# A change to a kernel

A Trainium2 kernel in raw Bass. Each change is traced through the code before it is run; then its result is given, and at the end why.

## The inputs

From the reference program:

~~~python
D_MODEL = 1024
BATCH = 1
SEQ = 1024
DEPTH = 1
DEC_BATCH = 1
DEC_SEQ = 32
PAST_LEN = 128
CHUNK = 64
HEAD_DIM = 64
D_CONV = D_MODEL // 2
CONV_W = 3
SWA_HEADS = 8
SWA_KV = 2
WINDOW = 128
DSA_HEADS = 8
DSA_KV = 2
TOPK_MAX = 256
IDX_HEADS = 4
IDX_DIM = 64
QBLK = 128
D_FF = 2816
FFN_CONV_W = 3
EPS = 1e-6
NEG = -1e30
SCALE = HEAD_DIM ** -0.5
IDX_SCALE = IDX_DIM ** -0.5
SPLIT_SIZES = [D_CONV, D_CONV, D_CONV,
               SWA_HEADS * HEAD_DIM, SWA_KV * HEAD_DIM, SWA_KV * HEAD_DIM,
               DSA_HEADS * HEAD_DIM, DSA_KV * HEAD_DIM, DSA_KV * HEAD_DIM,
               IDX_HEADS * IDX_DIM, IDX_DIM, IDX_HEADS,
               D_MODEL, D_MODEL, D_MODEL]
SPLIT_POINTS = [int(v) for v in np.cumsum(SPLIT_SIZES)[:-1]]
P_IN = int(sum(SPLIT_SIZES))
kernel_name = 'hybrid_streaming_encoder_step'
_drawn_inputs = setup_inputs
def setup_inputs(seed: int = 0) -> dict:
    key = jax.random.key(seed)
    ks = jax.random.split(key, 24)
    def nrm(k, shape, scale):
        return jax.random.normal(k, shape, jnp.float32) * scale
    swa_cache = min(WINDOW, PAST_LEN)
    return {
        'x_prompt': nrm(ks[0], (BATCH, SEQ, D_MODEL), 1.0),
        'x_sample': nrm(ks[1], (DEC_BATCH, DEC_SEQ, D_MODEL), 1.0),
        'state_conv_a': nrm(ks[2], (DEPTH, DEC_BATCH, CONV_W - 1, D_CONV), 0.5),
        'cache_swa_k': nrm(ks[3], (DEPTH, DEC_BATCH, swa_cache, SWA_KV, HEAD_DIM), 1.0),
        'cache_swa_v': nrm(ks[4], (DEPTH, DEC_BATCH, swa_cache, SWA_KV, HEAD_DIM), 1.0),
        'cache_dsa_k': nrm(ks[5], (DEPTH, DEC_BATCH, PAST_LEN, DSA_KV, HEAD_DIM), 1.0),
        'cache_dsa_v': nrm(ks[6], (DEPTH, DEC_BATCH, PAST_LEN, DSA_KV, HEAD_DIM), 1.0),
        'cache_idx_k': nrm(ks[7], (DEPTH, DEC_BATCH, PAST_LEN, IDX_DIM), 1.0),
        'state_ffn_conv': nrm(ks[8], (DEPTH, DEC_BATCH, FFN_CONV_W - 1, D_FF), 1.0),
        'norm_mix': 1.0 + nrm(ks[9], (DEPTH, D_MODEL), 0.1),
        'w_in': nrm(ks[10], (DEPTH, D_MODEL, P_IN), D_MODEL ** -0.5),
        'conv_a': nrm(ks[11], (DEPTH, CONV_W, D_CONV), 0.5),
        'w_a_out': nrm(ks[12], (DEPTH, D_CONV, D_MODEL), D_CONV ** -0.5),
        'attn_sinks': nrm(ks[13], (DEPTH, SWA_HEADS), 0.5),
        'w_swa_o': nrm(ks[14], (DEPTH, SWA_HEADS * HEAD_DIM, D_MODEL), (SWA_HEADS * HEAD_DIM) ** -0.5),
        'w_dsa_o': nrm(ks[15], (DEPTH, DSA_HEADS * HEAD_DIM, D_MODEL), (DSA_HEADS * HEAD_DIM) ** -0.5),
        'w_out': nrm(ks[16], (DEPTH, D_MODEL, D_MODEL), D_MODEL ** -0.5),
        'norm_ffn': 1.0 + nrm(ks[17], (DEPTH, D_MODEL), 0.1),
        'w_gate': nrm(ks[18], (DEPTH, D_MODEL, D_FF), D_MODEL ** -0.5),
        'w_up': nrm(ks[19], (DEPTH, D_MODEL, D_FF), D_MODEL ** -0.5),
        'conv_ffn': nrm(ks[20], (DEPTH, FFN_CONV_W, D_FF), 0.5),
        'w_down': nrm(ks[21], (DEPTH, D_FF, D_MODEL), D_FF ** -0.5),
        'norm_final': 1.0 + nrm(ks[22], (D_MODEL,), 0.1),
    }
def setup_inputs(seed=0):
    import zlib
    import numpy as np
    out = dict(_drawn_inputs(seed))
    spreads = {}
    factors = {'attn_sinks': 45.146}
    for name, (base, spread) in spreads.items():
        noise = np.random.default_rng([zlib.crc32(name.encode()), seed]).standard_normal(out[name].shape)
        drawn = base * np.exp(spread * noise) if base else spread * noise
        out[name] = __import__('jax').numpy.asarray(drawn.astype(out[name].dtype))
    for name, factor in factors.items():
        out[name] = (out[name] * factor).astype(out[name].dtype)
    return out
~~~

## The kernel

This version passes the check below. Parts that the changes do not touch are left out, as marked.

~~~python
from contextlib import ExitStack, contextmanager
import concourse.bass as bass
from concourse import mybir
ALU = mybir.AluOpType
ACT = mybir.ActivationFunctionType
F32 = mybir.dt.float32
F32R = mybir.dt.float32r
BF16 = mybir.dt.bfloat16
P = 128
D = 1024
KT = D // P
SEQ, DEC = 1024, 32
# ... lines 13 to 16 left out
NT = SEQ // P
D_CONV = 512
CT = D_CONV // P
HD = 64
NH, NKV = 8, 2
NJ = NH // NKV
PAST = 128
CHUNK = 64
TOPK, TOPK_S = 256, (PAST + DEC) // 4
IDXH = 4
# ... lines 27 to 30 left out
NEG = -1e30
TAKEN = -3.0e38
# ... lines 33 to 54 left out
HALF = TOK // 2
# ... lines 56 to 59 left out
DOWN_ORDER = (Q_A11, Q_S1, Q_S2, Q_S4, Q_S3, Q_A12, Q_A22)
# ... lines 61 to 68 left out
SEL = [i for i in range(NT) if (i + 1) * P > TOPK]
SEL_AT = {}
_at = 0
for _i in (7, 5, 6, 3, 4, 2):
    SEL_AT[_i] = _at
    _at += (_i + 1) * P
SEL_COLS = _at
assert sorted(SEL_AT) == SEL
PACKED = SEL_AT[2]
TILES = (0, 1, 3, 4, 5, 6, 7, 2)
LAST_ROUNDS = {3: (1, 1, 1, 1), 4: (1, 1, 1, 1), 5: (2, 2, 2, 2), 6: (2, 2, 2, 2), 7: (3, 3, 2, 0)}
assert sum(map(sum, LAST_ROUNDS.values())) == TOPK // 8
ROUNDS = ((0, 240), (240, 720), (720, TOK))
SPARSE_ORDER = (0, 1, 4, 5, 6, 7, 3, 2)
MM_US = 0.461e-3
FIRST_SLOTS = {(-1, 0): KT, (-1, 1): 3}
def sparse_slots():
    places, weights = list(FIRST_SLOTS), [0] * len(FIRST_SLOTS)
    steps = [2] + [max((i + 2) // 2, 1) for i in TILES for _ in range(NKV * 2)]
    costs = [(3 * (b - a) * MM_US, q) for r, (a, b) in enumerate(ROUNDS)
             for q in range(KT * r, KT * r + KT) for t in range(KT)]
    total = sum(cost for cost, _ in costs[sum(FIRST_SLOTS.values()):])
# ... lines 91 to 96 left out
    scale = total / sum(weights)
    out, at, spent, due = {}, 0, 0.0, 0.0
    for place, weight in zip(places, weights):
        tiles, splits, ended = 0, [], None
        due += weight * scale
        last = place == places[-1]
        while at < len(costs) and ended is None and (
# ... lines 104 to 114 left out
    assert at == len(costs), (at, len(costs))
# ... lines 116 to 123 left out
def units_before(y):
    rest = len(LATE_GATES) * NB * UNITS - sum(EARLY_UNITS)
    return sum(EARLY_UNITS) + rest * max(y, 0) // STEPS_W
# ... lines 127 to 136 left out
class Steps:
    def __init__(self, eng, sem):
        self.eng, self.sem, self.n, self.marked = eng, sem, 0, 0
    def mark(self, instruction):
        instruction.then_inc(self.sem, 1)
        self.n, self.marked = self.n + 1, self.marked + 1
        return instruction
    def wait(self, mark=None):
# ... lines 145 to 153 left out
def build(nc, ins, outs):
    with ExitStack() as ctx:
        def sem(name):
            return ctx.enter_context(nc.semaphore(name))
# ... lines 158 to 186 left out
        O_SUM = place("attn_sum", [P, NJ, TOK], F32, 30)
# ... lines 188 to 228 left out
        U = place("conv_in", [P, TOK + 4], F32, 42, 2 * 4256)
# ... lines 230 to 239 left out
        V_T = place("v_columns", [P, TOK], F32, 38, 8192)
# ... lines 241 to 284 left out
        def keep(name, cols, rows=P):
# ... lines 286 to 296 left out
        WI = keep("idx_w_rows", IDXH * (NT + 1))
# ... lines 298 to 305 left out
        assert base + top <= nc.sbuf_usable_end, (base + top, nc.sbuf_usable_end)
# ... lines 307 to 310 left out
        PS = ctx.enter_context(nc.psum_tensor("ps", [P, 8, BANK], F32))
# ... lines 312 to 323 left out
        rows_t, rows_out = sem("rows_t"), sem("rows_out")
# ... lines 325 to 333 left out
        sink_in, inverse = sem("sink_in"), sem("inverse")
        probs = [sem("probs_ready0"), sem("probs_ready1")]
        piece_done, gate_out, merged = sem("piece_done"), sem("gate_out"), sem("merged")
        masks_out = sem("masks_out")
        pt_done, pt_hi, pt_lo, pv_done = sem("pt_done"), sem("pt_hi"), sem("pt_lo"), sem("pv_done")
        v_hi, v_lo = sem("v_hi"), sem("v_lo")
        o_part, o_sum, o_hi, o_lo = sem("o_part"), sem("o_sum"), sem("o_hi"), sem("o_lo")
        xr_in = [sem(f"xr_in{k}") for k in range(NT // 2 + 1)]
        xr_t, xr_out = sem("xr_t"), sem("xr_out")
        g_hi, g_lo, res_sq, ssq_sum = sem("g_hi"), sem("g_lo"), sem("res_sq"), sem("ssq_sum")
        ss_done, ss_var, ss_pow, ss_rstd, rb_done, rb_ready = (
            sem(n) for n in ("ss_done", "ss_var", "ss_pow", "ss_rstd", "rb_done", "rb_ready"))
        conv_out, silu_done, silu_scaled, f_hi, f_lo = (
# ... lines 347 to 379 left out
        def sparse_gate(r, j):
            a, b = ROUNDS[r]
            if r == 0:
                return GATE0[:, j, :], lambda bank: bank
            if r == 1:
                return GATES[:, 2 * j:2 * j + 2, 0:a], lambda bank: bank.rearrange("p (h n) -> p h n", h=2)
            return GATES[:, j, ROUNDS[1][0]:ROUNDS[1][0] + b - a], lambda bank: bank
# ... lines 387 to 390 left out
        def group(k, rows=P):
# ... lines 392 to 436 left out
        def f_loads(g, t):
            return sum(t < n for n in DOWN_GROUPS[:g + 1])
        def quarter_of(half, part):
            return RAW[:, half, KH * part:KH * (part + 1), :].rearrange("p k n -> p (k n)")
# ... lines 441 to 443 left out
        assert sorted(Y_ORDER) == sorted((*LATE_ROWS, *EARLY_ROWS)) and set(Y_ORDER[:len(LATE_ROWS)]) == set(LATE_ROWS)
# ... lines 445 to 447 left out
        def y_count(i):
            return Y_BY[i], sum(Y_BY[a] == Y_BY[i] for a in Y_ORDER[:Y_ORDER.index(i) + 1])
        def tile_at(buf, j):
            return buf[:, bass.ds(j, 1), :].rearrange("p a (b n) -> p (a b) n", b=NB)
        def pairs(kind, first):
            x, q, o = first
            out = []
            window = kind == "window"
            for i in (NT, *range(NT)) if window else (NT, *TILES):
                sample = i == NT
                for g in range(1 if sample else NKV):
                    for half in range(1 if sample else 2):
                        if sample:
                            n, first_block, blocks = PAST + DEC, 0, 2
                            mask = None if window else MASK_S[:, :]
                            sinks, negative = SINK_S[:, :], NEG_SINK[:, NH:NH + NKV]
                        else:
                            first_block = max(i - 1, 0) if window else 0
                            blocks = i + 1 - first_block
                            n = blocks * P
                            if window and i > 0:
                                mask = MASKW[:, :]
                            elif n <= TOPK:
                                mask = MASK0[:, 2 * P - n:2 * P]
                            else:
                                mask = (MASK if i == TILES[-1] else MASK16)[:, SEL_AT[i]:SEL_AT[i] + n]
                            head = g * NJ + 2 * half
                            sinks, negative = SINK[:, head:head + 2], NEG_SINK[:, head:head + 2]
                        size = 1 if sample else 2
                        chunks = [list(range(a, min(a + size, blocks))) for a in range(0, blocks, size)]
                        out.append(dict(x=x, i=i, g=g, half=half, sample=sample, window=window, n=n,
                                        first=first_block, chunks=chunks, q=q, mask=mask, sinks=sinks, negative=negative, ub=x % 3,
                                        o=o, last=sample or half == 1))
                        x += 1
                        q += len(chunks)
                        o += sample or half == 1
            return out, (x, q, o)
        WINDOW, _next = pairs("window", (0, 0, 0))
        SPARSE, _next = pairs("sparse", _next)
        for kind in (WINDOW, SPARSE):
            for r, pair in enumerate(kind):
                if pair["window"]:
                    pair["at"], pair["ahead"] = (0, 11904 // 4, 14016 // 4)[r % 3], 2
                elif r < 1 + 2 * NKV * TILES.index(5):
                    pair["at"], pair["ahead"] = (0, 10240 // 4, 5120 // 4)[r % 3], 2
                else:
                    pair["at"], pair["ahead"] = 8192 // 4 * ((r + 1) % 2), 1
                former = kind[max(r - (3 if pair["ahead"] == 2 else 2), 0)]
                pair["free"] = former["q"] + len(former["chunks"]) if r >= 3 else 0
# ... lines 497 to 499 left out
        def probs_of(pair, h):
            a = pair["at"] + h * (pair["n"] + (2 if pair["window"] else 0))
# ... lines 502 to 505 left out
        def scores_of(pair, h):
            if pair["window"]:
                return PS[:, 2 * h, 0:pair["n"]]
            return PS[:, 2 * h:2 * h + 2, :].rearrange("p b n -> p (b n)")[:, 0:pair["n"]]
        def sums_bank(pair, g):
            return 6 + g if pair["window"] else 3 if pair["sample"] and g == 1 else 7
        def value_parts(a, b, high):
            parts = V_PARTS[:, a:b, :].rearrange("p t (q d) -> p t q d", d=HD)
            return parts[:, :, 0:4:3, :] if high else parts[:, :, 1:3, :]
        def attn_rows(buf, pair, g):
            n = DEC if pair["sample"] else P
            return buf[HD * g:HD * (g + 1), :, pair["i"] * P:pair["i"] * P + n]
        def attn_bank(pair, g, rows_of_group):
            r, n = HD * rows_of_group, DEC if pair["sample"] else P
            return PS[r:r + HD, sums_bank(pair, g), 0:NJ * n].rearrange("p (j t) -> p j t", j=NJ)
        def parts_before(pair):
            return pair["o"] if pair["window"] else pair["o"] - 1
        def groups_of(pair):
            return range(NKV) if pair["sample"] else [pair["g"]]
        X_BATCHES = [(0, 2), (2, 4), (4, 6), (6, NT + 1)]
        R_IDX_C, R_IDX_W, R_IDX_K = 0, 1, 2
        R_B_C, R_B_V = 5, 7
        R_C_C, R_C_V = 10, 14
        TRIPLES = [(0, 4), (4, 8), (8, 9)]
        K_LAST = [(NT - 1, NT + 1)]
        SCORED = [NT, SEL[3], SEL[0], SEL[5], SEL[1], SEL[2], SEL[4]]
# ... lines 532 to 538 left out
        def _(sp):
# ... lines 540 to 564 left out
            def plain(k, src, tiles=KT, to=RAW):
                half = tiles // 2
                return [(to[:, k, 0:half, :], src[:, 0:half]), (to[:, k, half:tiles, :], src[:, half:tiles])]
# ... lines 568 to 571 left out
            load(1, [(RAW[:, 1, a:a + 4, 0:HD + IDXH], w_in[:, a:a + 4, C_KI:C_KI + HD + IDXH]) for a in (0, 4)])
# ... lines 573 to 627 left out
            sp.wait_ge(s_done, 2 * (len(WINDOW) + len(SPARSE)))
# ... lines 629 to 650 left out
            def load_quarters(f, half):
                if f == 1:
                    sp.wait_ge(lo_ready, J_FFN + half)
                else:
                    sp.wait_ge(sums_ready, sums_before(f))
                    sp.wait_ge(q_lo_ready, products_before(f - 1) + Q_A12 + 1 if half == 0 else products_before(f))
                for dst, src in plain(half, columns(w_u if half else w_g, f * P)):
                    sp.dma_start(dst, src).then_inc(quarter_in[half], 16)
# ... lines 659 to 670 left out
            def load_halved(g, t):
# ... lines 672 to 679 left out
                for a, half in enumerate(to):
                    sp.dma_start(half, F_OUT[f, :, a * HALF:(a + 1) * HALF]).then_inc(f_in[t], 16)
            def load_pair(m):
# ... lines 683 to 686 left out
                for half in range(2):
                    if p == 0:
                        sp.wait_ge(lo_ready, J_DOWN[g - 1] + KT - 2 + half)
# ... lines 690 to 757 left out
        def _(pool):
            step = Steps(pool, pool_step)
# ... lines 760 to 762 left out
            step.wait()
# ... lines 764 to 769 left out
            def half(rows):
# ... lines 771 to 793 left out
            for n in range(1, J_B + 1):
                split(0, n // 2, n % 2, tiles=tiles_of(n))
                if n == J_A + 8:
                    pool.wait_ge(rows_out, R_IDX_K + 3)
# ... lines 798 to 810 left out
            pool.wait_ge(rows_out, R_B_V + 3)
# ... lines 812 to 830 left out
            def late_gate(q):
# ... lines 832 to 836 left out
                step.wait()
                nc.gpsimd.tensor_tensor(acc, acc, gate, ALU.add).then_inc(taken[w % 2] if p == NB - 1 else merged, 1)
# ... lines 839 to 861 left out
            def add(j):
                pool.wait_ge(taken[1], J_GB // 2 + j + 1)
                acc = tile_at(MACC, j)
                nc.gpsimd.tensor_tensor(acc, acc, tokens(T1[:, 0:TOK]), ALU.add).then_inc(merged, 1)
# ... lines 866 to 878 left out
            pool.wait_ge(rows_out, R_C_V + 3)
# ... lines 880 to 908 left out
            def weight_sums(f, part):
                n = sums_before(f)
                if part == 0:
                    for half in range(2):
                        pool.wait_ge(quarter_in[half], 32 * f)
                    pool.wait_ge(sums_ready, n)
                    pool.wait_ge(q_lo_ready, products_before(f - 1) + Q_S1 + 1)
                    nc.gpsimd.tensor_tensor(S1[:, :], A21, A22, ALU.add).then_inc(sums_ready, 1)
# ... lines 917 to 927 left out
            def pair_sums(m):
# ... lines 929 to 936 left out
                nc.gpsimd.tensor_tensor(DSUM[Q_S1][:, :], a21, a22, ALU.add).then_inc(pair_sum, 1)
# ... lines 938 to 956 left out
            for f in range(1, FT):
# ... lines 958 to 966 left out
                gate, sample = U[:, 2 + HALF:2 + SEQ], U[:, SEQ + 4:TOK + 4]
                nc.gpsimd.tensor_tensor(gate, gate, T3[:, HALF:SEQ], ALU.mult)
                nc.gpsimd.tensor_tensor(sample, sample, T3[:, SEQ:TOK], ALU.mult).then_inc(conv_ready, 1)
# ... lines 970 to 988 left out
        def _(pe):
# ... lines 990 to 1047 left out
            def idx_rows(m):
                a, b = TRIPLES[m]
                pe.wait_ge(rows_out, R_IDX_K + m - 1)
# ... lines 1051 to 1054 left out
            def idx_score(c):
                i, h = SCORED[c // IDXH], c % IDXH
                n = (i + 1) * P if i < NT else PAST + DEC
                if c == 0:
                    pe.wait_ge(rows_out, R_IDX_W + 1)
# ... lines 1060 to 1074 left out
            for m in range(3 * CT):
# ... lines 1076 to 1078 left out
                if m == 4:
                    scores[7] = lambda: (pe.wait_ge(idx_relu, len(SCORED) * IDXH), idx_rows(0))
# ... lines 1081 to 1138 left out
            def row_group(r, src, a, b):
                pe.wait_ge(rows_out, r - 1)
# ... lines 1141 to 1144 left out
            def attention_jobs(n0, side, r_c, k_tiles):
                def cached():
                    pe.wait_ge(side_in[side], 32)
                    pe.wait_ge(rows_out, r_c)
# ... lines 1149 to 1159 left out
                values = [group_of(r_v + m, V_T, a, b) for m, (a, b) in enumerate(TRIPLES)]
                project(n0, 2, 0, H_HI, H_LO, between=dict(zip((0, 1, 5), values)))
# ... lines 1162 to 1165 left out
                pe.wait_ge(rows_out, r_v + 3)
# ... lines 1167 to 1169 left out
            def qk(pair):
# ... lines 1171 to 1173 left out
                if pair["sample"]:
                    pe.wait_ge(staged, 5 if pair["window"] else 7)
                    for h in range(2):
                        rows = slice(HD * h, HD * (h + 1))
# ... lines 1178 to 1180 left out
                m, at, k0 = 2 * pair["g"] + pair["half"], pair["i"] * P, pair["first"] * P
                k_hi, k_lo = K_HI[pair["g"]], K_LO[pair["g"]]
                for a in range(0, n, BANK):
                    b = min(a + BANK, n)
                    for turn, (q, k) in enumerate(((Q_HI, k_hi), (Q_HI, k_lo), (Q_LO, k_hi))):
                        for h in range(2):
                            rows = slice(HD * h, HD * (h + 1))
# ... lines 1188 to 1191 left out
            def pt(pair, c):
# ... lines 1193 to 1198 left out
                for at, b in enumerate(pair["chunks"][c]):
                    rows = DEC if pair["sample"] and b == 1 else P
                    for h in range(2):
                        last = h == 1 and b == pair["chunks"][c][-1]
                        transpose(PS[0:rows, 4 + q % 2, (2 * at + h) * P:(2 * at + h + 1) * P],
                                  probs_of(pair, h)[:, b * P:b * P + rows], pt_done if last else None)
            def pv(pair, c):
                q, g = pair["q"] + c, pair["g"]
                pe.wait_ge(pt_hi, q + 1)
                pe.wait_ge(pt_lo, q + 1)
                if c == 0 and pair["half"] == 0:
                    before = pair["o"] - (1 if pair["sample"] or (pair["i"], g) == (0, 0) or not pair["window"] else 2)
                    if before >= 0:
                        pe.wait_ge(o_sum, before + 1)
                blocks = len(pair["chunks"]) * (1 if pair["sample"] else 2)
                for at, b in enumerate(pair["chunks"][c]):
                    if pair["sample"]:
# ... lines 1216 to 1221 left out
                    end = b == pair["chunks"][-1][-1]
                    for p in (PT_HI, PT_LO):
                        last = nc.tensor.matmul(PS[:, sums_bank(pair, g),
                                                   2 * P * pair["half"]:2 * P * (pair["half"] + 1)],
                                                V_PARTS[:, key, g * P:(g + 1) * P],
                                                p[:, q % 2, 2 * P * at:2 * P * (at + 1)],
                                                start=b == 0 and p is PT_HI, stop=end and p is PT_LO)
                last.then_inc(pv_done, 1)
            def attend_window(ps):
# ... lines 1231 to 1233 left out
                for y, pair in enumerate(ps):
# ... lines 1235 to 1239 left out
                    if y > 0:
                        pv(ps[y - 1], len(ps[y - 1]["chunks"]) - 1)
                    for c in range(1, len(pair["chunks"])):
# ... lines 1243 to 1245 left out
                pv(last, len(last["chunks"]) - 1)
                pe.wait_ge(masked, 2 * (last["x"] + 1))
            def attend_sparse(ps):
# ... lines 1249 to 1251 left out
                for y, pair in enumerate(ps):
# ... lines 1253 to 1255 left out
                    for c in range(len(pair["chunks"])):
# ... lines 1257 to 1455 left out
        def _(act):
            def copy(out, in_):
                return nc.scalar.activation(out, in_, ACT.Copy)
# ... lines 1459 to 1481 left out
            for i in range(NT + 1):
# ... lines 1483 to 1492 left out
                elif i >= 5:
# ... lines 1494 to 1501 left out
            for n in range(1, J_A):
# ... lines 1503 to 1505 left out
                if n < 3:
                    for p0 in (0, HD):
                        rows = slice(p0, p0 + HD)
                        last = nc.scalar.mul(tokens(QI[rows, 2 * (n - 1) + p0 // HD, :]),
                                             PS[rows, NB * k:NB * k + NB, 0:PIECE], SCALE)
                    last.then_inc(idx_hi, 1)
                else:
                    nc.scalar.mul(tokens(WIT[:, :]), PS[HD:HD + IDXH, NB * k:NB * k + NB, 0:PIECE], IDXH ** -0.5)
# ... lines 1514 to 1516 left out
            def idx_relus(m):
                if m == 0:
                    act.wait_ge(rows_t, R_IDX_C + 1)
                    act.wait_ge(tables_ready, 1)
                    copy(KSI[:, 0:PAST], PS[:, 6, 0:PAST]).then_inc(rows_out, 1)
                    act.wait_ge(rows_t, R_IDX_W + 1)
                    w0 = IDXH * SEL[0]
                    copy(WI[:, w0:IDXH * (NT + 1)], PS[:, 7, w0:IDXH * (NT + 1)]).then_inc(rows_out, 1)
                for c, _ in idx_steps(m):
                    i = SCORED[c // IDXH]
                    n = (i + 1) * P if i < NT else PAST + DEC
                    act.wait_ge(idx_s, c + 1)
                    if c >= 2:
                        act.wait_ge(idx_sum, c - 1)
                    src = PS[:, 6:8, :].rearrange("p b n -> p (b n)")[:, 0:n]
                    nc.scalar.activation(S_SB[:, c % 2, 0:n], src, ACT.Relu).then_inc(idx_relu, 1)
                if m == 5:
                    for y, (a, b) in enumerate(TRIPLES):
                        act.wait_ge(rows_t, R_IDX_K + y + 1)
                        r = rows_of(a)
                        copy(KI_ROWS[0:r, a:b, :],
                             PS[0:r, 6 + y % 2, 0:(b - a) * HD].rearrange("p (t d) -> p t d", d=HD)
                             ).then_inc(rows_out, 1)
# ... lines 1540 to 1543 left out
            for m in range(3 * CT):
# ... lines 1545 to 1553 left out
                elif m % 3 == 1:
# ... lines 1555 to 1580 left out
            def sparse_gates(y, c):
# ... lines 1582 to 1590 left out
                if ended == 0:
                    act.wait_ge(masks_out, len(SEL) - 1)
# ... lines 1593 to 1602 left out
            def attention_jobs(n0, side, r_c, k_tiles):
# ... lines 1604 to 1608 left out
                own = [slice(HD * g, HD * (g + 1)) for g in range(NKV)]
# ... lines 1610 to 1620 left out
                for m in range(NJ):
                    i, k = 1 + m // 2, m % 2
                    following(n0, i, k, WIN)
                    if m == 0:
                        act.wait_ge(rows_t, r_c + 1)
                        copy(KS[:, 0:PAST], PS[:, 6 + r_c % 2, 0:PAST]).then_inc(rows_out, 1)
# ... lines 1627 to 1632 left out
            def rows_from(dst, tiles, r, side):
                for m, (a, b) in enumerate(tiles):
                    act.wait_ge(rows_t, r + m + 1)
                    bank = 6 + (r + m) % 2
                    if b - a == 2:
                        copy(dst[:, a, :], PS[:, bank, 0:P])
                        copy(dst[0:DEC, a + 1, :], PS[0:DEC, bank, P:2 * P]).then_inc(rows_out, 1)
                        continue
                    n = rows_of(a)
                    src = PS[0:n, bank, 0:(b - a) * P].rearrange("p (t d) -> p t d", d=P)
                    if dst is V_ROWS and n == P:
                        copy(value_parts(a, b, True), src.rearrange("p t (g d) -> p t g d", g=NKV)).then_inc(v_hi, 1)
                        act.wait_ge(v_lo, 2 * (side - 1) + m + 1)
                    elif dst is V_ROWS:
                        copy(VS[0:n, :], src[:, 0, :])
                    copy(dst[0:n, a:b, :], src).then_inc(rows_out, 1)
            def exp(pair, h):
                x, ub = pair["x"], pair["ub"]
                act.wait_ge(negated, 2 * x + (2 if pair["window"] else h + 1))
                if h == 0 and pair["window"]:
                    act.wait_ge(sink_in, x + 1)
                p = with_sink(pair, h) if pair["window"] else probs_of(pair, h)
# ... lines 1655 to 1660 left out
            def pt_high(pair, c):
                q = pair["q"] + c
                act.wait_ge(pt_done, q + 1)
                if q >= 2:
                    act.wait_ge(pv_done, q - 1)
                if pair["sample"]:
                    rows = DEC if c == 1 else P
                    copy(PT_S[0:rows, q % 2, 0:P], PS[0:rows, 4 + q % 2, 0:P]).then_inc(pt_hi, 1)
                else:
                    n = 2 * P * len(pair["chunks"][c])
                    copy(PT_HI[:, q % 2, 0:n], PS[:, 4 + q % 2, 0:n]).then_inc(pt_hi, 1)
            def low_share(pair):
                if not pair["sample"]:
                    g = pair["g"]
                    act.wait_ge(pv_done, pair["q"] + len(pair["chunks"]))
                    copy(attn_rows(O_SUM, pair, g), attn_bank(pair, g, 1 - g)).then_inc(o_part, 1)
            def output(pair):
                act.wait_ge(o_sum, pair["o"] + 1)
                for g in groups_of(pair):
                    last = copy(attn_rows(O_HI, pair, g), attn_rows(O_SUM, pair, g))
                last.then_inc(o_hi, 1)
            def attend_window(ps):
                for pair in ps[0:2]:
                    exp(pair, 0)
                    exp(pair, 1)
                normalise(ps[0], 1)
                for y, pair in enumerate(ps):
# ... lines 1688 to 1696 left out
                    for c in range(1, len(pair["chunks"])):
# ... lines 1698 to 1709 left out
            def attend_sparse(ps):
# ... lines 1711 to 1717 left out
                for y, pair in enumerate(ps):
                    ahead, count = front(ps, y), len(pair["chunks"])
                    after = ps[y + 1] if y + 1 < len(ps) else None
                    for c in range(max(count, 4)):
                        if c < count:
                            pt_high(pair, c)
                            sparse_gates(y, c)
                        if c == 0 and after and after["ahead"] == 2:
                            normalise(after, 1)
                        if c == 0 and y > 0 and ps[y - 1]["last"]:
                            low_share(ps[y - 1])
                        if c < 2 and ahead:
                            exp(ahead, c)
                        if c == 2 and after and after["ahead"] == 1:
                            normalise(after, 1)
                    if y > 0 and ps[y - 1]["last"]:
# ... lines 1734 to 1741 left out
            attend_sparse(SPARSE)
            act.wait_ge(stored[2], 16 * 4)
            def merged_high(m):
                act.wait_ge(sum_ready, m + 1)
                apart(act)
                nc.scalar.mul(tile_at(M_HI, SPARSE_ORDER[m]), tokens(merge_at(m)), 0.5).then_inc(m_hi, 1)
# ... lines 1748 to 1961 left out
        def _(dve):
            step = Steps(dve, vector_step)
# ... lines 1964 to 1972 left out
            def rsqrt(rows, var, power, power_done, n):
# ... lines 1974 to 1978 left out
                step.wait()
                step.mark(V_.tensor_tensor(t, t, var, ALU.mult))
                step.wait()
                step.mark(V_.tensor_scalar(t, t, -0.5, 1.5, ALU.mult, ALU.add))
                step.wait()
                return V_.tensor_tensor(power, power, t, ALU.mult)
            step.mark(V_.memset(SS[:, :], 1.0))
            step.wait()
# ... lines 1987 to 1989 left out
            step.wait()
# ... lines 1991 to 2000 left out
            def x_variance(m):
                a, b = X_BATCHES[m]
                dve.wait_ge(x_sq, b)
                V_.tensor_scalar(ss[:, 1, a:b], ss[:, 0, a:b], 1.0 / D, EPS,
                                 ALU.mult, ALU.add).then_inc(x_var, 1)
            x_variance(0)
            dve.wait_ge(ng_in, 16)
            for m, (a, b) in enumerate(X_BATCHES):
                dve.wait_ge(x_var, m + 1)
                step.mark(rsqrt(P, ss[:, 1, a:b], ss[:, 2, a:b], x_pow, m + 1))
                step.wait()
# ... lines 2012 to 2029 left out
            step.mark(V_.tensor_scalar(NEG_SINK[:, 0:NH], SINK[:, :], -1.0, None, ALU.mult))
            step.wait()
            for n in range(1, J_A):
                k = n % 2
                dve.wait_ge(idx_hi, n)
                if n == 3:
                    for rows in (slice(0, HD), slice(HD, P)):
# ... lines 2037 to 2040 left out
                for p0 in (0, HD):
                    rows, other = slice(p0, p0 + HD), slice(HD - p0, 2 * HD - p0)
# ... lines 2043 to 2049 left out
            V_.tensor_copy(WS[:, :].rearrange("p (r t) -> p r t", t=DEC),
                           WIT[:, SEQ:TOK].unsqueeze(1).broadcast_to([IDXH, 4, DEC])).then_inc(staged, 1)
            dve.wait_ge(rows_out, R_IDX_C + 1)
            V_.tensor_copy(KSI[0:HD, PAST:PAST + DEC], KI[0:HD, SEQ:TOK])
            V_.tensor_copy(KSI[HD:P, PAST:PAST + DEC], KI[0:HD, SEQ:TOK]).then_inc(staged, 2)
            def score(i):
                return MASK[:, SEL_AT[i]:SEL_AT[i] + (i + 1) * P] if i < NT else MASK_S[:, :]
            def idx_sums(m):
                if m == 0:
                    dve.wait_ge(rows_out, R_IDX_W + 1)
                for c, _ in idx_steps(m):
                    i, h = SCORED[c // IDXH], c % IDXH
                    s = score(i)
                    n = s.shape[1]
                    w = WI[:, IDXH * i + h:IDXH * i + h + 1]
                    dve.wait_ge(idx_relu, c + 1)
                    if h == 0:
                        V_.tensor_scalar(s, S_SB[:, c % 2, 0:n], w, None, ALU.mult).then_inc(idx_sum, 1)
                        continue
                    dve.wait_ge(idx_sum, c)
                    V_.scalar_tensor_tensor(s, S_SB[:, c % 2, 0:n], w, s, ALU.mult, ALU.add).then_inc(idx_sum, 1)
                    if h == IDXH - 1 and i < NT:
                        dve.wait_ge(idx_sum, c + 1)
                        step.mark(V_.memset(s[0:CHUNK, n - CHUNK:n], NEG))
            def select(*work):
                after = {}
                for r in range(max(rounds for _, rounds in work)):
                    for find in (True, False):
                        for slot, (i, rounds) in enumerate(work):
                            if r >= rounds:
                                continue
                            s, top = score(i), TOP8[:, 8 * slot:8 * slot + 8]
                            if slot in after:
                                step.wait(after[slot])
                            else:
                                step.wait()
                            apart(dve)
                            step.mark(V_.max(top, s) if find else V_.match_replace(s, top, s, TAKEN))
                            after[slot] = step.marked
                step.wait()
            def to_mask(i):
                if i in (NT, TILES[-1]):
                    step.mark(V_.tensor_scalar(score(i), score(i), TAKEN, NEG, ALU.not_equal, ALU.mult))
                    step.wait()
                    return
                mask = MASK16[:, SEL_AT[i]:SEL_AT[i] + (i + 1) * P]
                if SEL_AT[i] > 0:
                    V_.tensor_scalar(mask, score(i), TAKEN, NEG, ALU.not_equal, ALU.mult).then_inc(masks_out, 1)
                    return
                copy = MASK_T[:, 0:(i + 1) * P]
                step.mark(V_.tensor_scalar(copy, score(i), TAKEN, NEG, ALU.not_equal, ALU.mult))
                step.wait()
# ... lines 2102 to 2111 left out
            def states(t, width, at_state, at_new):
# ... lines 2113 to 2116 left out
                step.mark(V_.tensor_copy(U[:, SEQ + 2:SEQ + 4].unsqueeze(2), old[:, :, bass.ds(t, 1)]))
                step.wait()
            def convolve(taps, out):
                n = TOK + 2
                step.mark(V_.tensor_scalar(out[:, 0:n], U[:, 0:n], taps[0], None, ALU.mult))
                for w in (1, 2):
                    step.wait()
                    last = V_.scalar_tensor_tensor(out[:, 0:n], U[:, w:n + w], taps[w], out[:, 0:n],
                                                   ALU.mult, ALU.add)
                    if w == 1:
                        step.mark(last)
# ... lines 2128 to 2130 left out
            for m in range(3 * CT):
                i, k, t = m // 2, m % 2, m // 3
                idx_sums(m)
                if m in SELECTS_A:
                    select((SEL[3], SELECTS_A[m]))
# ... lines 2136 to 2143 left out
                step.wait()
# ... lines 2145 to 2162 left out
            def sparse_merge():
# ... lines 2164 to 2168 left out
                for m, j in enumerate(SPARSE_ORDER):
# ... lines 2170 to 2184 left out
                    V_.tensor_tensor(tokens(merge_at(m)), tile_at(MACC, j), tokens(T1[:, 0:TOK]),
                                     ALU.add).then_inc(sum_ready, 1)
# ... lines 2187 to 2189 left out
            def attention_jobs(n0, side, r_v, *work):
# ... lines 2191 to 2202 left out
                for m in range(NJ + 2):
                    k = m % 2
                    if m == 2:
                        dve.wait_ge(rows_out, (R_B_C if side == 1 else R_C_C) + 1)
# ... lines 2207 to 2220 left out
                    if m == 0:
                        dve.wait_ge(q_hi, heads + 1)
                        dve.wait_ge(lo_ready, n0 + 1)
                        own = [slice(HD * g, HD * (g + 1)) for g in range(NKV)]
# ... lines 2225 to 2233 left out
            def mask_max(pair, h):
                x, ub, n, window = pair["x"], pair["ub"], pair["n"], pair["window"]
# ... lines 2236 to 2242 left out
                if pair["mask"] is None:
                    V_.tensor_scalar(out, scores_of(pair, h), SCALE, None, ALU.mult, ALU.max,
                                     accum_out=top).then_inc(masked, 1)
                else:
                    V_.tensor_tensor_reduce(out=out, in0=scores_of(pair, h), in1=pair["mask"], scale=SCALE,
                                            scalar=-3.4e38, op0=ALU.add, op1=ALU.max,
                                            accum_out=top).then_inc(masked, 1)
                if not window:
# ... lines 2251 to 2260 left out
            def window_step(ahead, after, pair):
# ... lines 2262 to 2272 left out
                if pair:
                    pt_low(pair, 0)
                    if pair["sample"]:
                        pt_low(pair, 1)
            def pt_low(pair, c):
                q = pair["q"] + c
                if pair["sample"]:
# ... lines 2280 to 2282 left out
                else:
                    n = 2 * P * len(pair["chunks"][c])
                    dve.wait_ge(pt_hi, q + 1)
                    V_.tensor_tensor(PT_LO[:, q % 2, 0:n], PS[:, 4 + q % 2, 0:n],
                                     PT_HI[:, q % 2, 0:n].bitcast(F32), ALU.subtract).then_inc(pt_lo, 1)
            def output(pair):
                if pair["sample"]:
                    dve.wait_ge(pv_done, pair["q"] + len(pair["chunks"]))
                    for g in range(NKV):
                        last = V_.tensor_copy(attn_rows(O_SUM, pair, g), attn_bank(pair, g, g))
                else:
                    g, out = pair["g"], attn_rows(O_SUM, pair, pair["g"])
                    dve.wait_ge(o_part, parts_before(pair))
                    last = V_.tensor_tensor(out, attn_bank(pair, g, g), out, ALU.add)
                last.then_inc(o_sum, 1)
            def attend(ps):
                window = ps[0]["window"]
                for pair in ps[0:2]:
                    if window:
# ... lines 2302 to 2305 left out
                if window:
# ... lines 2307 to 2310 left out
                for y, pair in enumerate(ps):
                    ahead, count = front(ps, y), len(pair["chunks"])
                    after = ps[y + 1] if y + 1 < len(ps) else None
                    if window:
                        window_step(ahead, after, pair)
                    else:
# ... lines 2317 to 2319 left out
                            invert(after, 1)
                        if ahead:
                            mask_max(ahead, 0)
                            mask_max(ahead, 1)
                        for c in range(max(count, 4)):
                            if c < count:
                                pt_low(pair, c)
                            if c == 0 and y > 0 and ps[y - 1]["last"]:
                                output(ps[y - 1])
                            if c <= 1 and after and not early:
                                invert(after, c)
                            at = 2 * pair["g"] + pair["half"]
                            if c >= 4 - LAST_ROUNDS.get(pair["i"], (0,) * 4)[at]:
                                select((TILES[-1], 1))
                        if pair["i"] == TILES[-2] and at == 2:
                            to_mask(TILES[-1])
                    if window and y > 1 and ps[y - 2]["last"]:
                        output(ps[y - 2])
                    if window and y % 2 == 1 and y < 28:
                        select((SEL[1], 1))
                output(ps[-1])
            for j in range(KT):
                n = J_GA + 1 + j
                done(0, n // 2, n % 2)
                if j == 0:
                    dve.wait_ge(taken[0], evicted(J_GA))
                    V_.scalar_tensor_tensor(tile_at(MACC, j), tokens(T0[:, 0:TOK]), 1.0, group(n % 2), ALU.add,
                                            ALU.mult).then_inc(taken[n % 2], 1)
                select((SEL[5], 2))
            select((SEL[5], 1), (SEL[3], 3))
            dve.wait_ge(gate_out, 1)
            V_.scalar_tensor_tensor(tile_at(MACC, 1), tokens(T0[:, 0:TOK]), 1.0, tile_at(MACC, 1), ALU.add,
                                    ALU.mult).then_inc(taken[1], 1)
            attention_jobs(J_B, 1, R_B_V, ((NT, TOPK_S // 8), (SEL[3], 2)), ((SEL[5], 4),), ((SEL[5], 3), (SEL[3], 1)),
                           ((SEL[5], 4),), ((SEL[5], 4),))
            to_mask(NT)
            to_mask(SEL[5])
            to_mask(SEL[3])
            attend(WINDOW)
            gates(J_GB, ((SEL[4], 2), (SEL[2], 1), (SEL[1], 1)), ((SEL[4], 2), (SEL[2], 1)))
            to_mask(SEL[4])
            attention_jobs(J_C, 2, R_C_V, ((SEL[2], 2), (SEL[1], 1)), *[((SEL[2], 3), (SEL[1], 2))] * 4,
                           ((SEL[2], 2), (SEL[1], 1)))
            attend(SPARSE)
# ... lines 2364 to 2371 left out
            def residual(i, k):
                    j = 2 * i + k
                    done(J_WO, i, k)
                    V_.tensor_tensor(tile_at(X2, j), group(k), tile_at(X2, j), ALU.add).then_inc(taken[k], 1)
# ... lines 2376 to 2382 left out
                    V_.tensor_tensor(T0[:, 0:TOK], T0[:, 0:TOK], T1[:, 0:TOK], ALU.add).then_inc(ssq_sum, 1)
# ... lines 2384 to 2408 left out
            def first_sum(n):
                to, x, y, op = ((S1, A21, A22, ALU.add), (S2, S1[:, :], A11, ALU.subtract),
                                (S4, A12, S2[:, :], ALU.subtract), (S3, A21, A11, ALU.subtract))[n]
                if n == 0:
                    for half in range(2):
                        dve.wait_ge(quarter_in[half], 32)
# ... lines 2415 to 2423 left out
            def gate_first(f):
# ... lines 2425 to 2427 left out
                V_.tensor_tensor(halves(U[:, 2:2 + HALF]), bank_pair(Y_PAIR), halves(X1[:, :]),
                                 ALU.add).then_inc(first_gate, 1)
            def up_last(f):
                dve.wait_ge(product_done, products_before(f) + Q_S3 + 1)
                dve.wait_ge(snapped, 3 * (f - 1) + 3)
                V_.tensor_tensor(halves(Z1[:, :]), bank_pair(x_pair(f)), halves(Z1[:, :]), ALU.add).then_inc(last_up, 1)
            def gate_last(f):
# ... lines 2435 to 2440 left out
                V_.tensor_tensor(U[:, SEQ + 4:TOK + 4], z[:, 1, prompt:QP], X2B[:, QP + prompt:HALF],
                                 ALU.add).then_inc(last_gate, 1)
# ... lines 2443 to 2502 left out
            def add(m, q):
# ... lines 2504 to 2507 left out
                V_.tensor_tensor(to, bank_pair(pair_banks(m, q)), to, ALU.add).then_inc(added, 1)
            def down_add(g, j):
                dve.wait_ge(job_done, J_DOWN[g] + j)
                V_.tensor_tensor(tile_at(X2, j), group(j % 2), tile_at(X2, j), ALU.add).then_inc(taken[j % 2], 1)
# ... lines 2512 to 2529 left out
            def following_lows(m, i):
                p = m % PAIRS
                if p == 0:
                    own = {0: DOWN_ORDER[4:5], 1: DOWN_ORDER[5:]}.get(i, ())
# ... lines 2534 to 2537 left out
            def square_sum(n, squares=SQ[:, :], a=0, e=TOK):
                dve.wait_ge(res_sq, KT + n + 1)
                dve.wait_ge(ssq_sum, KT + 2 + n)
                V_.tensor_tensor(SSQ[:, a:e], SSQ[:, a:e], squares, ALU.add).then_inc(ssq_sum, 1)
            def variance(rows, bank):
# ... lines 2543 to 2546 left out
                V_.tensor_scalar(ss[:, 1, a:b], PS[:, bank, a:b], 1.0 / D, EPS, ALU.mult, ALU.add).then_inc(y_var, 1)
# ... lines 2548 to 2561 left out
            V_.tensor_scalar(ss[0:96, 1, 0:11], PS[0:96, 6, 0:11], 1.0 / D, EPS,
                             ALU.mult, ALU.add).then_inc(ss_var, 1)
# ... lines 2564 to 2721 left out
~~~

## The check

Each version is built for the chip and then run in the instruction-level simulator with its race detector on. The run must end, and the outputs must be finite and agree with the reference within bounds. A version can fail by a data race, a semaphore race, a deadlock, NaN or inf, wrong values, a read of memory that it has not written, or a refusal by the build. The simulator fills memory that was never written with NaN and refuses most reads of bytes that still belong to an earlier tile.

## Change 1, to the kernel above

~~~diff
--- before.py
+++ after.py
@@ -338,6 +338,7 @@
         pt_done, pt_hi, pt_lo, pv_done = sem("pt_done"), sem("pt_hi"), sem("pt_lo"), sem("pv_done")
         v_hi, v_lo = sem("v_hi"), sem("v_lo")
         o_part, o_sum, o_hi, o_lo = sem("o_part"), sem("o_sum"), sem("o_hi"), sem("o_lo")
+        half_part, half_sum = sem("half_part"), sem("half_sum")
         xr_in = [sem(f"xr_in{k}") for k in range(NT // 2 + 1)]
         xr_t, xr_out = sem("xr_t"), sem("xr_out")
         g_hi, g_lo, res_sq, ssq_sum = sem("g_hi"), sem("g_lo"), sem("res_sq"), sem("ssq_sum")
@@ -486,6 +487,7 @@
         SPARSE, _next = pairs("sparse", _next)
         for kind in (WINDOW, SPARSE):
             for r, pair in enumerate(kind):
+                pair["z"] = r - 1 if kind is SPARSE else None
                 if pair["window"]:
                     pair["at"], pair["ahead"] = (0, 11904 // 4, 14016 // 4)[r % 3], 2
                 elif r < 1 + 2 * NKV * TILES.index(5):
@@ -518,8 +520,11 @@
         def attn_bank(pair, g, rows_of_group):
             r, n = HD * rows_of_group, DEC if pair["sample"] else P
             return PS[r:r + HD, sums_bank(pair, g), 0:NJ * n].rearrange("p (j t) -> p j t", j=NJ)
-        def parts_before(pair):
-            return pair["o"] if pair["window"] else pair["o"] - 1
+        def by_halves(pair):
+            return not pair["window"] and not pair["sample"]
+        def half_rows(pair):
+            g, own = pair["g"], slice(2 * pair["half"], 2 * pair["half"] + 2)
+            return attn_rows(O_SUM, pair, g)[:, own, :], lambda rows: attn_bank(pair, g, rows)[:, own, :]
         def groups_of(pair):
             return range(NKV) if pair["sample"] else [pair["g"]]
         X_BATCHES = [(0, 2), (2, 4), (4, 6), (6, NT + 1)]
@@ -1206,7 +1211,12 @@
                 q, g = pair["q"] + c, pair["g"]
                 pe.wait_ge(pt_hi, q + 1)
                 pe.wait_ge(pt_lo, q + 1)
-                if c == 0 and pair["half"] == 0:
+                if c == 0 and by_halves(pair):
+                    if pair["z"] == 0:
+                        pe.wait_ge(o_sum, pair["o"])
+                    elif pair["z"] > 1:
+                        pe.wait_ge(half_sum, pair["z"] - 1)
+                elif c == 0 and pair["half"] == 0:
                     before = pair["o"] - (1 if pair["sample"] or (pair["i"], g) == (0, 0) or not pair["window"] else 2)
                     if before >= 0:
                         pe.wait_ge(o_sum, before + 1)
@@ -1670,12 +1680,19 @@
                     n = 2 * P * len(pair["chunks"][c])
                     copy(PT_HI[:, q % 2, 0:n], PS[:, 4 + q % 2, 0:n]).then_inc(pt_hi, 1)
             def low_share(pair):
-                if not pair["sample"]:
+                if by_halves(pair):
+                    act.wait_ge(pv_done, pair["q"] + len(pair["chunks"]))
+                    out, bank = half_rows(pair)
+                    copy(out, bank(1 - pair["g"])).then_inc(half_part, 1)
+                elif not pair["sample"]:
                     g = pair["g"]
                     act.wait_ge(pv_done, pair["q"] + len(pair["chunks"]))
                     copy(attn_rows(O_SUM, pair, g), attn_bank(pair, g, 1 - g)).then_inc(o_part, 1)
             def output(pair):
-                act.wait_ge(o_sum, pair["o"] + 1)
+                if by_halves(pair):
+                    act.wait_ge(half_sum, pair["z"] + 1)
+                else:
+                    act.wait_ge(o_sum, pair["o"] + 1)
                 for g in groups_of(pair):
                     last = copy(attn_rows(O_HI, pair, g), attn_rows(O_SUM, pair, g))
                 last.then_inc(o_hi, 1)
@@ -1724,7 +1741,7 @@
                             sparse_gates(y, c)
                         if c == 0 and after and after["ahead"] == 2:
                             normalise(after, 1)
-                        if c == 0 and y > 0 and ps[y - 1]["last"]:
+                        if c == 0 and y > 0:
                             low_share(ps[y - 1])
                         if c < 2 and ahead:
                             exp(ahead, c)
@@ -2290,9 +2307,14 @@
                     dve.wait_ge(pv_done, pair["q"] + len(pair["chunks"]))
                     for g in range(NKV):
                         last = V_.tensor_copy(attn_rows(O_SUM, pair, g), attn_bank(pair, g, g))
+                elif by_halves(pair):
+                    out, bank = half_rows(pair)
+                    dve.wait_ge(half_part, pair["z"] + 1)
+                    V_.tensor_tensor(out, bank(pair["g"]), out, ALU.add).then_inc(half_sum, 1)
+                    return
                 else:
                     g, out = pair["g"], attn_rows(O_SUM, pair, pair["g"])
-                    dve.wait_ge(o_part, parts_before(pair))
+                    dve.wait_ge(o_part, pair["o"])
                     last = V_.tensor_tensor(out, attn_bank(pair, g, g), out, ALU.add)
                 last.then_inc(o_sum, 1)
             def attend(ps):
@@ -2324,7 +2346,7 @@
                         for c in range(max(count, 4)):
                             if c < count:
                                 pt_low(pair, c)
-                            if c == 0 and y > 0 and ps[y - 1]["last"]:
+                            if c == 0 and y > 0:
                                 output(ps[y - 1])
                             if c <= 1 and after and not early:
                                 invert(after, c)
~~~

### Trace

**Step 1. The hunks, in order.**
- Semaphores `half_part` and `half_sum` are added.
- `pair["z"] = r - 1` is set for SPARSE: the sample pair gets -1, the first tile pair 0.
- `parts_before` goes. `by_halves` is true for sparse pairs that are not the sample. `half_rows` slices two of the four heads of `O_SUM` and of the sums bank.
- PE `pv`: the wait before chunk 0 of a sparse tile pair moves from `o_sum` to `half_sum`, per pair.
- ACT `low_share`: sparse tile pairs copy one half and increment `half_part`. `output` waits `half_sum`.
- ACT `attend_sparse`: `low_share(ps[y - 1])` now runs for every y > 0.
- DVE `output`: sparse tile pairs add one half and increment `half_sum`. The window branch waits `o_part >= pair["o"]`.
- DVE `attend`: `output(ps[y - 1])` now runs for every y > 0.

**Step 2. Numbering.** WINDOW adds one `o` for its sample and one for each of 8 tiles and 2 groups, which is 17. The sparse sample has `o = 17`, and the first tile pair has `o = 18`, z = 0. Eight tiles, two groups and two halves give 32 pairs, z = 0..31, with half = z % 2. Even though `o` still advances for sparse tile pairs, no printed sparse tile line uses it as a count except z = 0.

**Step 3. Semaphores and their counts.** `half_part` is incremented only by ACT `low_share`, in z order, and DVE waits for `z + 1`. For z = 0 that is 1, for z = 15 it is 16, for z = 31 it is 32. `half_sum` has DVE as its only producer, also in z order. For a last-half pair, z = 1, ACT `output` waits `half_sum >= 2`, so both halves of `O_SUM` are complete before the copy to `O_HI`. In the window branch the old helper returned `pair["o"]` for window pairs, so that count is unchanged. With one in-order producer each, no wait can be met by another engine's increment.

**Step 4. Does the z = 0 wait cover the sample and the window?** `pe.wait_ge(o_sum, pair["o"])` is `o_sum >= 18`. The 17 window outputs and the sparse sample make 18 increments. The old condition for this pair was before = 17, wait 18, so it is equal. The window use of bank 7 and the sample's use of it are both drained before z = 0 writes.

**Step 5. Operands.** `attn_rows(O_SUM, pair, g)[:, own, :]` is [64, 2, 128], and `attn_bank(...)[:, own, :]` has the same shape: heads 0..1 are columns 0..255, heads 2..3 are 256..511. `pv` writes `2 * P * pair["half"]` onward, 256 columns, so the columns match. DVE reads one PSUM input at partition 64g and one SBUF input at 64g, legal for its one-PSUM-input limit. `O_SUM` is written by ACT before DVE reads it, ordered by `half_part`, and every head is written by one of the two halves.

**Step 6. Can the waits form a cycle?** In trip y, ACT runs `pt_high(pair, 0)` and then `low_share(ps[y - 1])`, which needs all of pair y-1's `pv_done`. DVE runs `pt_low(pair, 0)` and then `output(ps[y - 1])`. For z = 2, PE needs `half_sum >= 1`, set by DVE's `output` of z = 0 one trip earlier, before z = 2's own `pt_low`. For z = 31 it needs 30, which pair 29 supplies in trip 30's position, again earlier. No cycle shows. The PE order inside `attend_sparse` and the tail after ACT's loop are left out.

**Step 7. What keeps PE out of the bank while a half is read?** All sparse tile pairs have `sums_bank` = 7, since the branch is `3 if pair["sample"] and g == 1 else 7`. Take z = 4 (half 0) after z = 3 (half 1).
- `pv(z=4, 0)` waits `pt_hi`, `pt_lo` for its chunk and `half_sum >= 3`. Three sums mean z = 0, 1, 2 are read.
- z = 3 is still unread. It lies in columns 256..511 of bank 7. `low_share(z=3)` reads it on 64 partitions and DVE `output(z=3)` on the other 64.
- `pv(z=4)` writes columns 0..255 of bank 7 on all 128 partitions, since the weights are `g * P:(g + 1) * P`.

The bytes differ; the bank and the quadrants are the same. In the Trainium skill's PSUM page, TensorE writing a bank and quadrant while ScalarE or VectorE reads it raises a collision, disjoint columns included, and colliding reads mostly return wrong data.

**Step 8. Is some other chain ordering them?** On DVE, `pt_low(pair, c)` at c = 0 is issued directly before `output(ps[y - 1])`. Its `pt_lo` increment releases `pv(z, 0)`, so PE may write bank 7 just as DVE reads it. On ACT, `pt_high(pair, 0)` releases `pt_hi` before `low_share(ps[y - 1])`. Both release increments precede the reads on their queues. The left-out lines of PE's loop cannot wait on `half_sum`, a new name. For multi-chunk pairs `pv(z, 0)` cannot be put off to a later trip's work, because `pt_high` for chunk index q waits `pv_done >= q - 1`. Middle trips such as tile 7 (n = 1024, four chunks) therefore run `pv(z, 0)` within trip y, unordered against both reads.

**Step 9. Was the bank protected before?** Previously half 0 waited `o_sum >= o`, so both halves of the previous group had been read. Half 1 ran with no read of bank 7 pending, since `low_share` and `output` were called only after `last`. The removed wait excluded exactly this overlap.

**Step 10. Does accumulation break as well?** `start=b == 0 and p is PT_HI` clears the bits of the whole bank, but the neighbour's half is complete by then in PE order, and its data is not cleared. The sums themselves stay intact, so this question closes without a fault.

**Step 11. Weighing.** Counts, shapes and wait chains hold. The one fault is PE writing one half of bank 7 while ACT and DVE read the other, with nothing ordering them, from z = 1 onward. The forecast is a PSUM bank conflict reported as a data race, ahead of any numerical difference.

Verdict before the run: it fails with a data race (chance of passing: 10 in 100).

### Result

The version failed with a data race.

~~~text
PsumBankConflict: PSUM bank conflict (core 0): PE WRITE(ps) and the earlier DVE READ(ps) both use PSUM bank 7, partitions 0-31, and nothing orders them: the earlier instruction is DVE instruction #822 and engine PE is only synchronized with DVE instructions through #821.
Prior Instruction I-19640 : DVE TensorTensor wait:S[half_part]>=1 out=[dt.float32@attn_sum_74_set:[[4224, 64], [1056, 2], [1, 128]]] in=[dt.float32@ps_set+3584:[[4096, 64], [1, 256]], dt.float32@attn_sum_74_set:[[4224, 64], [1056, 2], [1, 128]]] op=AluOpType.add  update:S[half_sum]++1
Current Instruction I-6468 :  PE Matmult wait:S[pt_lo]>=38 out=[dt.float32@ps_set+3840:[[4096, 128], [1, 256]]] in=[dt.float32r@probs_t_hi_177_set+512:[[1024, 128], [1, 256]], dt.float32r@v_parts_176_set:[[2048, 128], [1, 128]]] start_tensor_calc=True stop_tensor_calc=False tile_size=(128, 128) tile_position=(0, 0) 
~~~

## Trying a fix

Steps 7 and 8 found this fault. The message shows its first case: DVE #822, with `half_part` >= 1, reads z = 0; PE, at `pt_lo` >= 38, writes z = 1 from column 256 of bank 7. `pv` must wait for the immediately preceding half, so `half_sum >= z`.

~~~diff
--- before.py
+++ after.py
@@ -1215,6 +1215,6 @@
                     if pair["z"] == 0:
                         pe.wait_ge(o_sum, pair["o"])
-                    elif pair["z"] > 1:
-                        pe.wait_ge(half_sum, pair["z"] - 1)
+                    else:
+                        pe.wait_ge(half_sum, pair["z"])
                 elif c == 0 and pair["half"] == 0:
                     before = pair["o"] - (1 if pair["sample"] or (pair["i"], g) == (0, 0) or not pair["window"] else 2)
~~~

`half_sum >= z` puts DVE's sum of z - 1 before PE's write, and `half_part` puts ACT's read before that sum. The sums stay per half. The new risk is a cycle, but both engines queue those reads directly behind the releases that PE already needs, as half 0 did in the original. A left-out wait on `o_sum` for sparse pairs would deadlock; that remains the main doubt. Chance of passing: 84 in 100.

The patched version passed the check.

The pass bears out `half_sum >= z` for z = 1 to 31 and shows no deadlock; the patched version was not run on a chip. The patch cures the fault and keeps per-half sums, but gives up the overlap of PE's writes with the reads of the preceding half. The forecast's "directly behind" holds for DVE; on ACT `sparse_gates`, and sometimes `normalise`, comes between. Its doubt about left-out `o_sum` waits was a guess.

## Why change 1 failed

The rule is in the Trainium skill's PSUM page: two engines need an order on one bank and quadrant, whatever the columns. Before the change, the guards `ps[y - 1]["last"]` kept reads away until both halves had ended, and the half 0 wait on `o_sum` held the next group back. A chip would be harmed whenever the accesses overlap: that page measured errors and wrong reads for disjoint columns too. This kernel was not run on one.

The trace in hindsight. The forecast was right. Steps 7 and 8 decided it: distinct columns, same bank, and a release ahead of DVE's read.

Step 9's "The removed wait excluded exactly this overlap" holds for z = 3 read against z = 4 written, but not for the pair reported. That wait stood only on `pair["half"] == 0`; the write of z = 1 is a half 1, and there, as the sentence before it in step 9 says, the guard `ps[y - 1]["last"]` kept the read away.

Step 8 is too wide in "For multi-chunk pairs". The wait `pv_done >= q - 1` forces chunk 0's `pv` only before the `pt_high` two chunks later, so within one trip it holds for pairs of three or more chunks, such as tile 7, and not for two-chunk pairs. The reported pair has one chunk.

The first run stopped at DVE against PE; ACT's read in `low_share` against PE was not reported, and the patched wait orders it too, through `half_part`. Step 6 left PE's loop and ACT's tail open; the patched version, which waits for one half more, ran to the end without a deadlock.

To carry over. When a change reads part of a PSUM bank earlier so that a matmul may fill the rest, check bank and quadrant rather than columns, and check whether the increment that releases the matmul is issued before the read.
